# A change to a kernel

A Trainium2 kernel in Tile. Each change is traced through the code before it is run; then its result is given, and at the end why.

## The inputs

From the reference program:

~~~python
D_MODEL = 1024
BATCH = 1
SEQ = 1024
DEPTH = 1
CHUNK = 64
PLE_DIM = 256
D_FF = 2816
NORM_EPS = 1e-6
S5_WIDTH = 512
S5_GROUP = 16
S5_GROUPS = S5_WIDTH // S5_GROUP
S5_STATE = 64
S5_DT_MIN = 1e-3
S5_DT_MAX = 1e-1
HG_HEADS = 8
HG_EXPAND = 128
HG_WIDTH = HG_HEADS * HG_EXPAND
N_BRANCHES = 2
IN_SPLITS = (S5_WIDTH, HG_WIDTH, HG_WIDTH, HG_WIDTH, HG_WIDTH, D_MODEL, D_MODEL)
IN_COLS = S5_WIDTH + 4 * HG_WIDTH + N_BRANCHES * D_MODEL
kernel_name = 'hybrid_s5_hgrn2_macaron_block'
_first_inputs = setup_inputs
_narrow_inputs = setup_inputs
~~~

The reference program's inputs, by name, type and shape:

~~~text
x: float32 [1, 1024, 1024]
p: float32 [1, 1, 1024, 256]
ffn1_norm: float32 [1, 1024]
ffn1_w_gate: float32 [1, 1024, 2816]
ffn1_w_up: float32 [1, 1024, 2816]
ffn1_w_down: float32 [1, 2816, 1024]
mix_norm: float32 [1, 1024]
w_in: float32 [1, 1024, 6656]
s5_lam_re: float32 [1, 32, 64]
s5_lam_im: float32 [1, 32, 64]
s5_log_dt: float32 [1, 32]
s5_b_re: float32 [1, 32, 64, 16]
s5_b_im: float32 [1, 32, 64, 16]
s5_c_re: float32 [1, 32, 16, 64]
s5_c_im: float32 [1, 32, 16, 64]
s5_d: float32 [1, 512]
s5_glu_val: float32 [1, 512, 1024]
s5_glu_gate: float32 [1, 512, 1024]
hg_lower_bound: float32 [2, 1024]
hg_out_norm: float32 [1, 1024]
hg_w_out: float32 [1, 1024, 1024]
w_merge_out: float32 [1, 1024, 1024]
ffn2_norm: float32 [1, 1024]
ffn2_w_gate: float32 [1, 1024, 2816]
ffn2_w_up: float32 [1, 1024, 2816]
ffn2_w_down: float32 [1, 2816, 1024]
ple_norm: float32 [1, 1024]
ple_w_gate: float32 [1, 1024, 1024]
ple_w_proj: float32 [1, 256, 1024]
final_norm: float32 [1024]
~~~

## The kernel

This version passes the check below. Parts that the changes do not touch are left out, as marked.

~~~python
import concourse.bass as bass
import concourse.tile as tile
from concourse import mybir
from concourse._compat import with_exitstack
F32 = mybir.dt.float32
F32R = mybir.dt.float32r
I32 = mybir.dt.int32
AF = mybir.ActivationFunctionType
ALU = mybir.AluOpType
P = 128
D = 1024
L = 1024
HALF = 512
KB = D // P
# ... lines 15 to 25 left out
SC = 16
HEADS = 8
HC = 128
NHC = L // HC
# ... lines 30 to 38 left out
class Weights:
    def __init__(self, tc, ctx, raw_bufs, hl_bufs):
        self.nc = tc.nc
        self.raw = ctx.enter_context(tc.tile_pool(name="wraw", bufs=raw_bufs))
        self.hl = ctx.enter_context(tc.tile_pool(name="whl", bufs=hl_bufs))
# ... lines 44 to 49 left out
    def _make(self, key, src):
        nc = self.nc
        raw = self.raw.tile([P, 1024], F32, tag="raw", name="wraw")
        nc.sync.dma_start(out=raw, in_=src)
        hi = self.hl.tile([P, 1024], F32R, tag="hi", name="whi")
        lo = self.hl.tile([P, 1024], F32R, tag="lo", name="wlo")
# ... lines 56 to 62 left out
    def get(self, key):
        while key not in self.made:
            assert len(self.made) < self.depth, key
            self._make(*self.order[self.pos])
            self.pos += 1
        return self.made[key]
    def done(self, *keys):
        for k in keys:
            del self.made[k]
        self.ahead()
class Block:
    def __init__(self, ctx, tc, io):
        self.tc = tc
        self.nc = nc = tc.nc
        self.io = io
        E = ctx.enter_context
        self.const = E(tc.tile_pool(name="const", bufs=1))
        self.ps = E(tc.tile_pool(name="ps", bufs=1, space=bass.MemoryType.PSUM))
        self.main = E(tc.tile_pool(name="main", bufs=1))
        self.dram = E(tc.tile_pool(name="dram", bufs=1, space=bass.MemoryType.DRAM))
        self.r1 = self.main.tile([P, 16, HALF], F32, name="r1")
        self.xh = self.main.tile([P, 16, HALF], F32R, name="xh")
        self.xl = self.main.tile([P, 16, HALF], F32R, name="xl")
        self.tmp = E(tc.tile_pool(name="tmp", bufs=8))
        self.w = Weights(tc, ctx, 3, 4)
        self.queue = []
        self.waiting = []
        c = self.const
        self.ones = c.tile([P, P], F32, name="ones")
        nc.vector.memset(self.ones, 1.0)
        self.rs = c.tile([P, 2, HALF], F32, name="rs")
        self.rst = c.tile([P, KB], F32, name="rst")
        self.gain = {}
    def load_consts(self):
        nc, c, io = self.nc, self.const, self.io
        for n in ["ffn1_norm", "mix_norm", "ffn2_norm", "ple_norm", "final_norm", "hg_out_norm"]:
            t = c.tile([P, KB], F32, name="g_" + n)
            nc.scalar.dma_start(out=t, in_=io[n])
            self.gain[n] = t
        self.ident = c.tile([P, P], F32, name="ident")
        nc.scalar.dma_start(out=self.ident, in_=io["c_ident"])
        self.masks = c.tile([P, 7, 64], F32, name="masks")
        nc.scalar.dma_start(out=self.masks, in_=io["c_mask"])
    def psum(self):
        return self.ps.tile([P, HALF], F32, tag="mm", name="mm", bufs=4)
    def aux(self):
        return self.ps.tile([P, HALF], F32, tag="aux", name="aux", bufs=4)
    def t(self):
        return self.tmp.tile([P, HALF], F32, tag="t", name="t")
    def tick(self):
        q = self.queue
        if q and isinstance(q[0], int):
            q[0] -= 1
# ... lines 116 to 122 stand in the diff
        for w in self.waiting:
            w[0] -= 1
        ready = [w for w in self.waiting if w[0] <= 0]
# ... lines 126 to 135 stand in the diff
    def split(self, i, src, lo_engine):
# ... lines 137 to 159 stand in the diff
        for k, x in blocks or [(k, k) for k in range(KB)]:
            c = slice(k * P, (k + 1) * P)
            i = 2 * x + h
            pairs.append((hi[:, c], lo[:, c], self.xh[:, i, :], self.xl[:, i, :]))
        self.mm3(ps, pairs, ticks=ticks)
        return ps
    def rsqrt_mean(self, out, ssum, n, tile=None):
        nc = self.nc
        tile = tile or self.t
        m, q, y = tile(), tile(), out
        nc.vector.tensor_scalar(out=m, in0=ssum, scalar1=1.0 / n, scalar2=EPS, op0=ALU.mult, op1=ALU.add)
        nc.vector.tensor_scalar(out=y.bitcast(I32), in0=m.bitcast(I32), scalar1=-0.5, scalar2=1597463007.0,
                                op0=ALU.mult, op1=ALU.add)
        for _ in range(3):
            nc.vector.tensor_tensor(out=q, in0=y, in1=y, op=ALU.mult)
            nc.vector.scalar_tensor_tensor(out=q, in0=q, scalar=-0.5, in1=m, op0=ALU.mult, op1=ALU.mult)
            nc.vector.scalar_tensor_tensor(out=y, in0=q, scalar=1.5, in1=y, op0=ALU.add, op1=ALU.mult)
    def sumsq_step(self, accs, j, h):
        nc = self.nc
        if j == 0:
            accs[h] = self.t()
            nc.scalar.activation(accs[h], self.hsrc(j, h), AF.Square)
        else:
            sq = self.t()
            nc.scalar.activation(sq, self.hsrc(j, h), AF.Square)
            nc.gpsimd.tensor_tensor(out=accs[h], in0=accs[h], in1=sq, op=ALU.add)
    def norm_rs(self, h, acc, out=None):
        ps = self.aux()
        self.nc.tensor.matmul(ps, self.ones, acc, start=True, stop=True)
        self.rsqrt_mean(self.rs[:, h, :], ps, D)
    def norm_x(self, j, h, gain):
        g = self.gain[gain][:, j:j + 1]
        i = 2 * j + h
        self.nc.scalar.activation(self.xh[:, i, :], self.hsrc(j, h), AF.Copy, scale=g)
        self.nc.vector.scalar_tensor_tensor(out=self.xl[:, i, :], in0=self.hsrc(j, h), scalar=g,
                                            in1=self.xh[:, i, :].bitcast(F32), op0=ALU.mult, op1=ALU.subtract)
    def units(self, unit, name, first=0, last=0, mid=None, end=None):
        def group(js):
            for h in range(2):
                for j in js:
                    unit(j, h)
                    if h:
                        self.w.done((name, j))
# ... lines 203 to 210 left out
    def ffn_plan(self, name):
        groups = [list(range(s, min(NF, s + GROUP))) for s in range(0, NF, GROUP)]
        io = self.io
        order = []
        for gi, g in enumerate(groups):
            for i, f in enumerate(g):
                order += [((name, "g", f), io[name + "_w_gate"][f]), ((name, "u", f), io[name + "_w_up"][f])]
                if gi and i == 0:
                    order += [((name, "d", q), io[name + "_w_down"][q]) for q in groups[gi - 1]]
        order += [((name, "d", f), io[name + "_w_down"][f]) for f in groups[-1]]
        self.w.plan(order)
        return groups
    def ffn(self, name, groups, apool, between=None, finish=None):
        nc, w = self.nc, self.w
        act = {}
        def gate_up(f, h):
            pg = self.proj((name, "g", f), h)
            pu = self.proj((name, "u", f), h)
            rs = self.rs[:, h, :]
            sg = self.t()
            nc.vector.tensor_tensor(out=sg, in0=pg, in1=rs, op=ALU.mult)
            nc.scalar.activation(sg, sg, AF.Silu)
            a = self.t()
            nc.vector.tensor_tensor(out=a, in0=pu, in1=rs, op=ALU.mult)
            nc.vector.tensor_tensor(out=a, in0=a, in1=sg, op=ALU.mult)
            ah, al = act[f]
            nc.scalar.activation(ah[:, h, :], a, AF.Copy)
            nc.vector.tensor_tensor(out=al[:, h, :], in0=a, in1=ah[:, h, :].bitcast(F32), op=ALU.subtract)
        def down(g, h, each=None):
            for j in range(KB):
                ps = self.psum()
                c = slice(j * P, (j + 1) * P)
                pairs = []
                for f in g:
                    hi, lo = w.get((name, "d", f))
                    pairs.append((hi[:, c], lo[:, c], act[f][0][:, h, :], act[f][1][:, h, :]))
                self.mm3(ps, pairs)
                dst = self.hsrc(j, h)
                nc.vector.scalar_tensor_tensor(out=dst, in0=ps, scalar=0.5, in1=dst, op0=ALU.mult, op1=ALU.add)
                if each:
                    each(j, h)
        for gi, g in enumerate(groups):
            for f in g:
                act[f] = (apool.tile([P, 2, HALF], F32R, tag="ah", name="ah"),
                          apool.tile([P, 2, HALF], F32R, tag="al", name="al"))
            for i, f in enumerate(g):
                for h in range(2):
                    gate_up(f, h)
                w.done((name, "g", f), (name, "u", f))
                if gi and i == 0:
# ... lines 261 to 268 stand in the diff
    def exp_small(self, pool, out, x, shape, tag):
        v = self.nc.vector
        n = pool.tile(shape, F32, name=tag + "n")
# ... lines 272 to 274 left out
        v.tensor_scalar(out=n, in0=r, scalar1=LOG2E, scalar2=MAGIC, op0=ALU.mult, op1=ALU.add)
        v.tensor_scalar(out=n, in0=n, scalar1=MAGIC, scalar2=None, op0=ALU.subtract)
        v.scalar_tensor_tensor(out=r, in0=n, scalar=-LN2_HI, in1=r, op0=ALU.mult, op1=ALU.add)
        v.scalar_tensor_tensor(out=r, in0=n, scalar=-LN2_LO, in1=r, op0=ALU.mult, op1=ALU.add)
        v.tensor_scalar(out=out, in0=r, scalar1=EXP_C[0], scalar2=EXP_C[1], op0=ALU.mult, op1=ALU.add)
        for c in EXP_C[2:]:
            v.tensor_tensor(out=out, in0=out, in1=r, op=ALU.mult)
            v.tensor_scalar(out=out, in0=out, scalar1=c, scalar2=None, op0=ALU.add)
        v.tensor_scalar(out=n1, in0=n, scalar1=0.5, scalar2=MAGIC, op0=ALU.mult, op1=ALU.add)
        v.tensor_scalar(out=n1, in0=n1, scalar1=MAGIC, scalar2=None, op0=ALU.subtract)
        v.tensor_tensor(out=n, in0=n, in1=n1, op=ALU.subtract)
        for e in (n1, n):
            v.tensor_scalar(out=e, in0=e, scalar1=127.0, scalar2=8388608.0, op0=ALU.add, op1=ALU.mult)
            v.tensor_copy(out=r.bitcast(I32), in_=e)
            v.tensor_tensor(out=out, in0=out, in1=r, op=ALU.mult)
    def lower_bound(self, p):
# ... lines 291 to 294 left out
        raw = p.tile([P, 2, HEADS], F32, name="lbraw")
        nc.sync.dma_start(out=raw, in_=self.io["hg_lower_bound"])
# ... lines 297 to 302 left out
        v.tensor_tensor(out=m, in0=e[:, 0, :], in1=e[:, 1, :], op=ALU.add)
        v.reciprocal(out=m, in_=m)
        v.tensor_tensor(out=self.lb, in0=e[:, 0, :], in1=m, op=ALU.mult)
        v.tensor_scalar(out=self.lb1, in0=self.lb, scalar1=-1.0, scalar2=1.0, op0=ALU.mult, op1=ALU.add)
    def cmul(self, pool, ore, oim, are, aim, bre, bim, shape):
# ... lines 308 to 315 left out
        v.tensor_tensor(out=oim, in0=oim, in1=t, op=ALU.add)
    def s5_params(self, pool):
        nc, io, c = self.nc, self.io, self.const
# ... lines 319 to 322 left out
        nc.sync.dma_start(out=lre, in_=io["s5_lam_re"])
        nc.sync.dma_start(out=lim, in_=io["s5_lam_im"])
        nc.sync.dma_start(out=a, in_=io["s5_log_dt"])
# ... lines 326 to 333 left out
        for out, shift in ((sn, 0.0), (cs, 0.25)):
            v.tensor_scalar(out=b, in0=a, scalar1=INV_2PI, scalar2=shift, op0=ALU.mult, op1=ALU.add)
            v.tensor_scalar(out=b, in0=b, scalar1=MAGIC, scalar2=MAGIC, op0=ALU.add, op1=ALU.subtract)
            v.tensor_copy(out=d, in_=a)
            for piece in TWO_PI:
                v.scalar_tensor_tensor(out=d, in0=b, scalar=-piece, in1=d, op0=ALU.mult, op1=ALU.add)
            if shift:
# ... lines 341 to 346 stand in the diff
        v.tensor_tensor(out=self.pim[1], in0=er, in1=sn, op=ALU.mult)
# ... lines 348 to 353 stand in the diff
        v.tensor_tensor(out=a, in0=a, in1=lre, op=ALU.max)
        v.tensor_scalar(out=b, in0=lim, scalar1=-1.0, scalar2=None, op0=ALU.mult)
        v.tensor_tensor(out=b, in0=b, in1=lim, op=ALU.max)
# ... lines 357 to 362 left out
        v.tensor_tensor(out=d, in0=d, in1=er, op=ALU.add)
# ... lines 364 to 384 left out
        nc.sync.dma_start(out=self.d5, in_=io["s5_d"])
# ... lines 386 to 388 left out
    def s5_mats(self, pool, b):
        nc, io = self.nc, self.io
# ... lines 391 to 395 left out
        for dst, n in ((c1, "s5_c1"), (c2, "s5_c2"), (b1, "s5_b1"), (b2, "s5_b2")):
            nc.sync.dma_start(out=dst, in_=io[n][:, gs, :])
# ... lines 398 to 428 left out
        ps = self.aux()
        for g in range(4):
            nc.tensor.transpose(ps[:, g * P:(g + 1) * P], pw[:, g, :, :].rearrange("p a b -> p (a b)"), self.ident)
        pt = self.t()
        nc.scalar.activation(pt, ps, AF.Copy)
        nc.sync.dma_start(out=self.pd[b], in_=pt.rearrange("p (g q) -> p g q", g=4))
        ps = self.aux()
# ... lines 436 to 438 left out
        kt = self.t()
        k4 = kt[0:GH, :].rearrange("p (g q) -> p g q", g=4)
        nc.scalar.activation(kt[0:GH, :], ps[0:GH, :], AF.Copy)
        dd = t("s5dd", [GH, 4, GH])
        v.tensor_tensor(out=dd, in0=self.d5[:, gs].unsqueeze(2).broadcast_to([GH, 4, GH]),
                        in1=self.ident[0:GH, 0:GH].unsqueeze(1).broadcast_to([GH, 4, GH]), op=ALU.mult)
        v.tensor_tensor(out=k4[:, :, 0:GH], in0=k4[:, :, 0:GH], in1=dd, op=ALU.add)
        nc.sync.dma_start(out=self.kd[:, gs, :], in_=k4)
    def s5_input(self):
# ... lines 448 to 450 left out
        for j in range(4):
            for h in range(2):
                ps = self.proj(("s5in", j), h)
                u = self.t()
                nc.vector.tensor_tensor(out=u.rearrange("p (s c) -> p c s", s=T5),
                                        in0=ps.rearrange("p (c s) -> p c s", s=T5),
                                        in1=self.rs[:, h, :].rearrange("p (c s) -> p c s", s=T5), op=ALU.mult)
                nc.sync.dma_start(out=self.su[j, :, :, h * HN:(h + 1) * HN],
                                  in_=u.rearrange("p (s c) -> p s c", s=T5))
            self.w.done(("s5in", j))
    def s5_steps(self, pool):
# ... lines 462 to 464 left out
        mm = self.r1[:, 8:16, :].rearrange("p b (g c) -> p (b g) c", g=4)
# ... lines 466 to 468 left out
        NS = NCH // SC
        r4 = xr.rearrange("p g (a i) -> p g a i", i=NS)
        i4 = xi.rearrange("p g (a i) -> p g a i", i=NS)
        steps = []
        def load():
            nc.gpsimd.memset(mm, 0.0)
            nc.vector.memset(xs[:, :, 0:1], 0.0)
            for s in range(T5):
                nc.sync.dma_start(out=u2[16 * s:16 * s + 16, :, :],
# ... lines 478 to 484 stand in the diff
            ps = self.aux()
            for g in range(4):
                nc.tensor.matmul(ps[:, g * P:(g + 1) * P], pt[:, g, :], u2[:, 4 * b + g, :], start=True, stop=True)
            p4 = ps.rearrange("p (a two c) -> p a two c", two=2, c=NCH)
            gp = slice(2 * b, 2 * b + 2)
            for gl in range(2):
                rows = slice(64 * gl, 64 * gl + 64)
                nc.scalar.activation(xr[rows, gp, :], p4[0:64, :, gl, :], AF.Copy)
                nc.scalar.activation(xi[rows, gp, :], p4[64:128, :, gl, :], AF.Copy)
        for b in range(8):
            steps.append(lambda b=b: feed(b))
        def madd(dre, dim, sre, sim, lre, lim, shape):
# ... lines 497 to 509 left out
            v.tensor_tensor(out=dre, in0=dre, in1=p1, op=ALU.add)
            v.tensor_tensor(out=dre, in0=dre, in1=p2, op=ALU.subtract)
            v.tensor_tensor(out=dim, in0=dim, in1=p3, op=ALU.add)
            v.tensor_tensor(out=dim, in0=dim, in1=p4, op=ALU.add)
        GP = G // 2
        def local(i):
            s = [P, GP, SC]
            bc = lambda x: x[:, 1, :].unsqueeze(2).broadcast_to(s)
# ... lines 518 to 530 stand in the diff
            bc = lambda x: x[:, i + 1, gs].unsqueeze(2).broadcast_to(s)
            madd(r4[:, gs, 1:, i], i4[:, gs, 1:, i], r4[:, gs, 0:SC - 1, NS - 1], i4[:, gs, 0:SC - 1, NS - 1],
                 bc(self.chr), bc(self.chi), s)
        def stack(b):
            gp = slice(2 * b, 2 * b + 2)
            x4 = xs.rearrange("p (a two) c -> p a two c", two=2)
            for gl in range(2):
                rows = slice(64 * gl, 64 * gl + 64)
                nc.scalar.activation(x4[0:64, gp, gl, 1:NCH], xr[rows, gp, 0:NCH - 1], AF.Copy)
                nc.scalar.activation(x4[64:128, gp, gl, 1:NCH], xi[rows, gp, 0:NCH - 1], AF.Copy)
        def outp(b):
            qt = pool.tile([P, 4, P], F32, tag="s5mat", name="s5qt", bufs=3)
            nc.sync.dma_start(out=qt, in_=self.qd[b])
            ps = self.aux()
            for g in range(4):
                o = ps[:, g * P:(g + 1) * P]
                nc.tensor.matmul(o, mm[:, 4 * b + g, :], u2[:, 4 * b + g, :], start=True, stop=False)
                nc.tensor.matmul(o, qt[:, g, :], xs[:, 4 * b + g, :], start=False, stop=True)
# ... lines 549 to 560 stand in the diff
                nc.sync.dma_start(out=self.sy.rearrange("j p s c -> (j p) s c")[:, s, :].rearrange(
                    "(g h) c -> h g c", h=GH), in_=u2[16 * s:16 * s + 16, :, :])
        steps.append(store)
        return steps
    def hg_setup(self, pool):
# ... lines 566 to 573 left out
        self.hsmall = pool.tile([P, HALF], F32, name="hsmall")
        self.hss = pool.tile([P, NHC], F32, name="hss")
        self.hrs = pool.tile([P, NHC], F32, name="hrs")
        self.small = pool
# ... lines 578 to 590 stand in the diff
        nc.scalar.activation(s1, z, AF.Sigmoid)
        nc.vector.tensor_scalar(out=self.hf[:, cols], in0=s1, scalar1=self.lb1[:, j:j + 1],
                                scalar2=self.lb[:, j:j + 1], op0=ALU.mult, op1=ALU.add)
        nc.scalar.activation(s2, z, AF.Sigmoid, scale=-1.0)
        nc.vector.tensor_scalar(out=self.hk[j % 2][:, cols], in0=s2, scalar1=self.lb1[:, j:j + 1],
# ... lines 596 to 602 stand in the diff
        nc.vector.tensor_tensor(out=self.hsrc(j, h), in0=s1, in1=z, op=ALU.mult)
    def hg_v(self, pr):
        nc = self.nc
        wa, wb = self.w.get(("va", pr)), self.w.get(("vb", pr))
        for t2 in range(NHC // 2):
            ps = self.psum()
            for q in range(2):
                tb = 2 * t2 + q
                h, o = tb // 4, (tb % 4) * P
                pairs = []
                for k in range(KB):
# ... lines 614 to 621 stand in the diff
                                     ps[:, q * 256:(q + 1) * 256], AF.Copy, scale=self.rst[:, tb:tb + 1])
    def hg_steps(self, j):
# ... lines 624 to 628 left out
        steps = []
        def level(li):
            h = LEVELS[li]
            nb = L // (2 * h)
            T = st["T"]
            for half in range(2):
                ps = self.aux()
                for c in range(4):
                    cc = slice((4 * half + c) * HC, (4 * half + c + 1) * HC)
                    nc.tensor.matmul(ps[:, c * HC:(c + 1) * HC], K[:, cc], Q[:, cc], start=True, stop=True)
                src = ps.rearrange("p (c b i) -> p c b i", c=4, i=2 * h)[:, :, :, h:2 * h]
                dst = self.hs[:, half * HALF:(half + 1) * HALF].rearrange(
                    "p (c b i) -> p c b i", c=4, i=2 * h)[:, :, :, h:2 * h]
                m = self.masks[:, li, :].bitcast(I32).rearrange("p (b i) -> p b i", i=h)
                m = m.unsqueeze(1).broadcast_to([P, 4, HC // (2 * h), h])
                v.copy_predicated(out=dst, mask=m, data=src)
            q3 = Q[:, 0:L].rearrange("p (b i) -> p b i", i=2 * h)[:, :, h:2 * h]
            k3 = K.rearrange("p (b i) -> p b i", i=2 * h)[:, :, 0:h]
            t3 = T[:, 0:2 * nb].rearrange("p (b two) -> p b two", two=2)
            te = t3[:, :, 0].unsqueeze(2).broadcast_to([P, nb, h])
            to = t3[:, :, 1].unsqueeze(2).broadcast_to([P, nb, h])
            v.tensor_tensor(out=q3, in0=q3, in1=te, op=ALU.mult)
            v.tensor_tensor(out=k3, in0=k3, in1=to, op=ALU.mult)
            if li == 0:
                T2 = self.t()
            elif li == 1:
                st["small"] = self.hsmall
                st["off"] = 0
            if li >= 1:
                T2 = st["small"][:, st["off"]:st["off"] + nb]
                st["off"] += nb
# ... lines 660 to 666 stand in the diff
                for c in range(4):
# ... lines 668 to 674 stand in the diff
                ps = self.aux()
                for c in range(4):
                    nc.tensor.matmul(ps[:, c * HC:(c + 1) * HC], self.hkt[:, 4 * half + c, :],
                                     self.hv[:, 4 * half + c, hd, :], start=True, stop=True)
                for c in range(4):
                    cc = 4 * half + c
                    o = ps[:, c * HC:(c + 1) * HC]
                    if cc == 0:
                        v.tensor_copy(out=self.hst[:, 1, :], in_=o)
# ... lines 684 to 690 stand in the diff
            for half in range(2):
                ps = self.aux()
                st["o"].append(ps)
                for c in range(4):
                    cc = 4 * half + c
                    cols = slice(cc * HC, (cc + 1) * HC)
                    o = ps[:, c * HC:(c + 1) * HC]
                    nc.tensor.matmul(o, self.hs[:, cols], self.hv[:, cc, hd, :], start=True, stop=cc == 0)
                    if cc:
                        nc.tensor.matmul(o, Q[:, cols], self.hst[:, cc, :], start=False, stop=True)
                if half == 0:
                    nc.tensor.matmul(ps[0:1, 0:HC], Q[:, L:L + 1], self.hst[:, NHC, :], start=True, stop=True)
                sq = self.t()
                nc.scalar.activation(sq, ps, AF.Square)
                v.reduce_sum(out=ss[:, 4 * half:4 * half + 4], in_=sq.rearrange("p (c v) -> p c v", c=4),
                             axis=mybir.AxisListType.X)
            rs = self.hrs
            self.rsqrt_mean(rs, ss, HC, lambda: self.small.tile([P, NHC], F32, tag="q", name="q", bufs=2))
            st["on"] = []
            for half in range(2):
                on = self.t()
                v.tensor_tensor(out=on.rearrange("p (c v) -> p c v", c=4),
# ... lines 713 to 719 stand in the diff
            for half in range(2):
                ps = self.aux()
                for c in range(4):
                    cc = slice(c * HC, (c + 1) * HC)
                    nc.tensor.transpose(ps[:, cc], st["on"][half][:, cc], self.ident)
                pieces = [(O[:, 0:HALF - 1], ps[:, 1:HALF]), (O[:, L - 1:L], ps[:, 0:1])] if half == 0 else [
                    (O[:, HALF - 1:L - 1], ps)]
                for o, p in pieces:
                    v.scalar_tensor_tensor(out=o, in0=p, scalar=g, in1=o, op0=ALU.mult, op1=ALU.mult)
        steps.append(back)
        return steps
    def mixer_plan(self):
        io = self.io
        o = [(("s5in", j), io["w_in"][j]) for j in range(4)]
        o += [(("ga", j), io["w_in"][36 + j]) for j in range(8)]
        o += [(("gb", j), io["w_in"][44 + j]) for j in range(8)]
        for pr in range(4):
            for j in (2 * pr, 2 * pr + 1):
                o += [(("q", j), io["w_in"][4 + j]), (("f", j), io["w_in"][12 + j]), (("gg", j), io["w_in"][28 + j])]
                if j == 2 * pr:
                    o += [(("va", pr), io["w_i"][2 * pr]), (("vb", pr), io["w_i"][2 * pr + 1])]
        o += [(("glu", j), io["s5_glu"][j]) for j in range(8)]
        o += [(("out", j), io["hg_w_out"][j]) for j in range(8)]
        o += [(("mrg", j), io["w_merge_out"][j]) for j in range(8)]
        self.w.plan(o)
    def rs_columns(self):
        nc = self.nc
        for h in range(2):
            ps = self.aux()
            for c in range(4):
                nc.tensor.transpose(ps[:, c * P:(c + 1) * P], self.rs[:, h, c * P:(c + 1) * P], self.ident)
            nc.vector.tensor_copy(out=self.rst[:, 4 * h:4 * h + 4],
                                  in_=ps.rearrange("p (c q) -> p c q", c=4)[:, :, 0])
    def mixer(self):
# ... lines 754 to 756 left out
        self.sa = self.dram.tile([8, 2, P, HALF], F32, name="sig_a")
        self.sb = self.dram.tile([8, 2, P, HALF], F32, name="sig_b")
        with self.tc.tile_pool(name="s5", bufs=1) as pool:
# ... lines 760 to 766 stand in the diff
                    nc.sync.dma_start(out=dst[j, h], in_=s)
                self.units(unit, n)
            self.flush()
        self.rs_columns()
        with self.tc.tile_pool(name="hg", bufs=1) as pool:
            self.hg_setup(pool)
            for j in range(HEADS):
                for key, fn in (("q", self.hg_q), ("f", self.hg_f), ("gg", self.hg_g)):
                    for h in range(2):
                        fn(j, h)
                        if key == "gg" and j == HEADS - 1:
                            self.glu_split(h)
# ... lines 779 to 786 stand in the diff
            self.glu()
            self.flush()
        return self.merge()
    def glu_load(self):
        self.yraw = []
        for j in range(4):
# ... lines 793 to 795 left out
            self.yraw.append(raw)
    def glu_split(self, h):
        nc = self.nc
        for j in range(4):
            hi, lo = self.xh[:, 2 * j + h, :], self.xl[:, 2 * j + h, :]
            hi3 = hi.rearrange("p (c s) -> p c s", s=T5)
            lo3 = lo.rearrange("p (c s) -> p c s", s=T5)
            for q in range(2):
                src = self.yraw[j][q].rearrange("p (s c) -> p c s", s=4)[:, h * 64:(h + 1) * 64, :]
                s = slice(4 * q, 4 * q + 4)
                nc.scalar.activation(hi3[:, :, s], src, AF.Copy)
                nc.vector.tensor_tensor(out=lo3[:, :, s], in0=src, in1=hi3[:, :, s].bitcast(F32), op=ALU.subtract)
    def glu(self):
        nc, w = self.nc, self.w
        v = nc.vector
        self.ma = self.dram.tile([8, 2, P, HALF], F32, name="mix_a")
# ... lines 812 to 819 stand in the diff
            v.tensor_tensor(out=s, in0=s, in1=sa, op=ALU.mult)
            nc.sync.dma_start(out=self.ma[j, h], in_=s)
# ... lines 822 to 825 left out
        self.units(unit, "glu", first=2, last=3, mid=lambda: (self.flush(), early(), self.out_split(0)))
# ... lines 827 to 831 left out
    def merge(self):
# ... lines 833 to 835 left out
        with self.tc.tile_pool(name="mx", bufs=1) as pool:
            mx = pool.tile([P, 16, HALF], F32, name="mx")
            def out(j, h):
# ... lines 839 to 841 left out
                ps = self.proj(("out", j), h, xmap)
                m = mx[:, 2 * j + h, :]
                v.tensor_tensor(out=m, in0=sb, in1=ps, op=ALU.mult)
                v.tensor_tensor(out=m, in0=m, in1=ma, op=ALU.add)
# ... lines 846 to 852 left out
            self.units(out, "out", first=2, last=2, mid=lambda: (reload(), mixed(0)))
            mixed(1)
        accs = [None, None]
        def unit(j, h):
            ps = self.proj(("mrg", j), h)
            d = self.hsrc(j, h)
            v.tensor_tensor(out=d, in0=d, in1=ps, op=ALU.add)
            self.sumsq_step(accs, j, h)
        def done(h):
            self.after(2 - h, lambda: self.norm_rs(h, accs[h]))
            for j in range(8):
                self.norm_x(j, h, "ffn2_norm")
        self.units(unit, "mrg", first=2, last=2, mid=lambda: done(0))
        done(1)
# ... lines 867 to 879 stand in the diff
            raw = self.w.raw.tile([P, 1024], F32, tag="raw", name="praw")
            nc.sync.dma_start(out=raw, in_=self.io["p"][k])
            nc.scalar.activation(self.ph[:, k, :], raw, AF.Copy)
            nc.vector.tensor_tensor(out=self.pl[:, k, :], in0=raw, in1=self.ph[:, k, :].bitcast(F32), op=ALU.subtract)
    def ple(self):
        nc, w = self.nc, self.w
        v = nc.vector
# ... lines 887 to 900 stand in the diff
                c = slice((2 * (j % 4) + k) * P, (2 * (j % 4) + k + 1) * P)
                pairs.append((whi[:, c], wlo[:, c], self.ph[:, k, cols], self.pl[:, k, cols]))
            self.mm3(ps, pairs)
            s = self.t()[:, 0:n]
            v.tensor_tensor(out=s, in0=pg, in1=self.rs[:, h, a:b], op=ALU.mult)
            nc.scalar.activation(s, s, AF.Sigmoid)
            v.tensor_tensor(out=s, in0=s, in1=ps, op=ALU.mult)
# ... lines 908 to 952 stand in the diff
    b = Block(ctx, tc, io)
    b.load_consts()
    g1 = b.ffn_plan("ffn1")
    b.w.get(("ffn1", "g", 0))
    for h in range(2):
        for j in range(KB):
            nc.sync.dma_start(out=b.hsrc(j, h), in_=io["x"][j, :, h * HALF:(h + 1) * HALF])
        if h == 0:
            b.w.get(("ffn1", "u", 0))
# ... lines 962 to 964 left out
    b.ple_plan()
    accs = [None, None]
# ... lines 967 to 974 stand in the diff
        def each(j, h):
            b.norm_x(j, h, gain)
            b.sumsq_step(accs, j, h)
# ... lines 978 to 992 stand in the diff
        b.ffn("ffn2", g2, apool, None, finish("ple_norm", False))
    with tc.tile_pool(name="ple", bufs=1) as pool:
        b.ple_load(pool)
        b.ple()
_INS = ["x", "p", "ffn1_norm", "ffn1_w_gate", "ffn1_w_up", "ffn1_w_down", "mix_norm", "w_in", "w_i",
        "s5_lam_re", "s5_lam_im", "s5_log_dt", "s5_b1", "s5_b2", "s5_c1", "s5_c2", "s5_d", "s5_glu",
        "hg_lower_bound", "hg_out_norm", "hg_w_out", "w_merge_out", "ffn2_norm", "ffn2_w_gate", "ffn2_w_up",
        "ffn2_w_down", "ple_norm", "ple_w_gate", "ple_w_proj", "final_norm", "c_ident", "c_mask"]
def layout(np, a):
# ... lines 1002 to 1005 left out
    def col(g):
        return c(g.reshape(-1, P).T)
    r = {"x": c(a["x"][0].T).reshape(KB, P, L), "p": c(a["p"][0, 0].T).reshape(2, P, L)}
    for f in ("ffn1", "ffn2"):
        r[f + "_w_gate"] = units(a[f + "_w_gate"][0])
        r[f + "_w_up"] = units(a[f + "_w_up"][0])
        r[f + "_w_down"] = c(a[f + "_w_down"][0]).reshape(NF, P, D)
    for n in ("ffn1_norm", "mix_norm", "hg_out_norm", "ffn2_norm", "ple_norm"):
        r[n] = col(a[n][0])
    r["final_norm"] = col(a["final_norm"])
# ... lines 1016 to 1030 left out
    gv, gg = units(a["s5_glu_val"][0]), units(a["s5_glu_gate"][0])
    r["s5_glu"] = c(np.concatenate([gv, gg], axis=2))
# ... lines 1033 to 1035 left out
    r["ple_w_gate"] = units(a["ple_w_gate"][0])
    wp = a["ple_w_proj"][0].reshape(2, P, 2, 4, P)
    r["ple_w_proj"] = c(wp.transpose(2, 1, 3, 0, 4)).reshape(2, P, 1024)
# ... lines 1039 to 1045 left out
def kernel(**inputs):
# ... lines 1047 to 1051 left out
    io, feed = {}, {}
    for n in _INS:
        a = np.ascontiguousarray(arrays[n])
        feed[f"in_{n}_dram"] = a
        io[n] = nc.dram_tensor(f"in_{n}_dram", a.shape, mybir.dt.from_np(a.dtype), kind="ExternalInput").ap()
    io["out"] = nc.dram_tensor("out_0_dram", (KB, P, L), F32, kind="ExternalOutput").ap()
# ... lines 1058 to 1062 left out
~~~

## The check

Each version is built for the chip and then run in the instruction-level simulator with its race detector on. The run must end, and the outputs must be finite and agree with the reference within bounds. A version can fail by a data race, a semaphore race, a deadlock, NaN or inf, wrong values, a read of memory that it has not written, or a refusal by the build. The simulator fills memory that was never written with NaN and refuses most reads of bytes that still belong to an earlier tile. Tile gives a tile its slot at its first write; tiles of one tag take their slots in the order in which the code first writes them, while other ready work may be reordered; a deadlock over slots is found when the kernel is built.

## Change 1, to the kernel above

~~~diff
--- before.py
+++ after.py
@@ -116,7 +116,9 @@
             if q[0] <= 0:
                 q.pop(0)
         elif q:
-            q.pop(0)()
+            f = q.pop(0)
+            if not isinstance(f, str):
+                f()
     def after(self, n, fn):
         self.waiting.append([n, fn])
     def passed(self):
@@ -126,10 +128,14 @@
         self.waiting = [w for w in self.waiting if w[0] > 0]
         for _, fn in ready:
             fn()
-    def flush(self):
+    def flush(self, upto=None):
+        if upto and upto not in self.queue:
+            return
         while self.queue:
             f = self.queue.pop(0)
-            if not isinstance(f, int):
+            if f == upto:
+                return
+            if callable(f):
                 f()
     def hsrc(self, j, h):
         return self.r1[:, 2 * j + h, :]
@@ -137,23 +143,17 @@
         self.nc.scalar.activation(self.xh[:, i, :], src, AF.Copy)
         lo_engine.tensor_tensor(out=self.xl[:, i, :], in0=src,
                                 in1=self.xh[:, i, :].bitcast(F32), op=ALU.subtract)
-    def mm3(self, ps, pairs, start=True, stop=True, ticks=False):
+    def mm3(self, ps, pairs, start=True, stop=True, ticks=0):
         nc = self.nc
         n = len(pairs)
-        for i, (ah, al, bh, bl) in enumerate(pairs):
-            nc.tensor.matmul(ps, ah, bh, start=start and i == 0, stop=False)
-        if ticks:
-            self.tick()
-        for i, (ah, al, bh, bl) in enumerate(pairs):
-            nc.tensor.matmul(ps, ah, bl, start=False, stop=False)
-        if ticks:
-            self.tick()
-        for i, (ah, al, bh, bl) in enumerate(pairs):
-            nc.tensor.matmul(ps, al, bh, start=False, stop=stop and i == n - 1)
-        if ticks:
-            self.tick()
+        for p in range(3):
+            for i, (ah, al, bh, bl) in enumerate(pairs):
+                nc.tensor.matmul(ps, al if p == 2 else ah, bl if p == 1 else bh, start=start and p == 0 and i == 0,
+                                 stop=stop and p == 2 and i == n - 1)
+                if ticks and (i + 1) % ticks == 0:
+                    self.tick()
         self.passed()
-    def proj(self, key, h, blocks=None, ticks=False):
+    def proj(self, key, h, blocks=None, ticks=0):
         hi, lo = self.w.get(key)
         ps = self.psum()
         pairs = []
@@ -261,8 +261,8 @@
                     for h in range(2):
                         down(groups[gi - 1], h)
                     w.done(*[(name, "d", q) for q in groups[gi - 1]])
-            if between:
-                between(gi)
+                if between:
+                    between(f)
         for h in range(2):
             down(groups[-1], h, finish)
         w.done(*[(name, "d", q) for q in groups[-1]])
@@ -341,6 +341,7 @@
                 v.tensor_scalar(out=d, in0=d, scalar1=1.5707963267948966, scalar2=None, op0=ALU.add)
             v.tensor_scalar(out=d, in0=d, scalar1=3.1415925, scalar2=-3.1415925, op0=ALU.min, op1=ALU.max)
             nc.scalar.activation(out, d, AF.Sin)
+        yield
         self.pre = [None] + [tl("s5pr%d" % i) for i in range(1, T5 + 1)]
         self.pim = [None] + [tl("s5pi%d" % i) for i in range(1, T5 + 1)]
         v.tensor_tensor(out=self.pre[1], in0=er, in1=cs, op=ALU.mult)
@@ -348,6 +349,7 @@
         for i in range(2, T5 + 1):
             self.cmul(pool, self.pre[i], self.pim[i], self.pre[i // 2], self.pim[i // 2],
                       self.pre[i - i // 2], self.pim[i - i // 2], SH)
+        yield
         wr, wi = tl("s5wr"), tl("s5wi")
         sc, nr, ni = tl("s5sc"), tl("s5nr"), tl("s5ni")
         v.tensor_scalar(out=a, in0=lre, scalar1=-1.0, scalar2=None, op0=ALU.mult)
@@ -478,7 +480,7 @@
                                   in_=self.su.rearrange("j p s c -> (j p) s c")[:, s, :].rearrange(
                                       "(g h) c -> h g c", h=GH))
                 nc.sync.dma_start(out=mm[16 * s:16 * s + 16, :, 16 * s:P], in_=self.kd[:, :, 0:P - 16 * s])
-        steps += [load, 10]
+        steps += [load, 24]
         def feed(b):
             pt = pool.tile([P, 4, P], F32, tag="s5mat", name="s5pt", bufs=3)
             nc.sync.dma_start(out=pt, in_=self.pd[b])
@@ -518,13 +520,13 @@
             madd(r4[:, :, :, i], i4[:, :, :, i], r4[:, :, :, i - 1], i4[:, :, :, i - 1],
                  bc(self.chr), bc(self.chi), s)
         for i in range(1, NS):
-            steps += [lambda i=i: local(i), 1]
+            steps += [lambda i=i: local(i), 3]
         def carry(a0, a1):
             for a in range(a0, a1):
                 madd(r4[:, :, a, NS - 1], i4[:, :, a, NS - 1], r4[:, :, a - 1, NS - 1], i4[:, :, a - 1, NS - 1],
                      self.chr[:, NS, :], self.chi[:, NS, :], [P, GP])
         for a in range(1, SC, 5):
-            steps += [lambda a=a: carry(a, min(SC, a + 5)), 2]
+            steps += [lambda a=a: carry(a, min(SC, a + 5)), 6]
         def spread(g0, i):
             s = [P, 8, SC - 1]
             gs = slice(g0, g0 + 8)
@@ -549,12 +551,12 @@
             nc.scalar.activation(self.r1[:, b, :], ps, AF.Gelu_apprx_tanh)
         for g0 in (0, 8):
             for i in range(NS - 1):
-                steps.append(lambda g0=g0, i=i: spread(g0, i))
+                steps += [lambda g0=g0, i=i: spread(g0, i), 1]
             for b in range(g0 // 2, g0 // 2 + 4):
                 steps.append(lambda b=b: stack(b))
-        steps.append(3)
+        steps.append(6)
         for b in range(8):
-            steps.append(lambda b=b: outp(b))
+            steps += [lambda b=b: outp(b), 1]
         def store():
             self.sy = self.dram.tile([4, P, T5, NCH], F32, name="s5y_d")
             for s in range(T5):
@@ -578,13 +580,13 @@
         nc.vector.memset(self.hs, 0.0)
         for q in self.hq:
             nc.vector.memset(q, 0.0)
-    def hg_q(self, j, h, ticks=True):
-        ps = self.proj(("q", j), h, ticks=ticks)
+    def hg_q(self, j, h):
+        ps = self.proj(("q", j), h, ticks=4)
         self.nc.vector.scalar_tensor_tensor(out=self.hq[j % 2][:, 1 + h * HALF:1 + (h + 1) * HALF], in0=ps,
                                             scalar=QSCALE, in1=self.rs[:, h, :], op0=ALU.mult, op1=ALU.mult)
     def hg_f(self, j, h):
         nc = self.nc
-        ps = self.proj(("f", j), h, ticks=True)
+        ps = self.proj(("f", j), h, ticks=4)
         cols = slice(h * HALF, (h + 1) * HALF)
         z, s1, s2 = self.t(), self.t(), self.t()
         nc.vector.tensor_tensor(out=z, in0=ps, in1=self.rs[:, h, :], op=ALU.mult)
@@ -596,7 +598,7 @@
                                 scalar2=None, op0=ALU.mult)
     def hg_g(self, j, h):
         nc = self.nc
-        ps = self.proj(("gg", j), h, ticks=True)
+        ps = self.proj(("gg", j), h, ticks=4)
         z, s1 = self.t(), self.t()
         nc.vector.tensor_tensor(out=z, in0=ps, in1=self.rs[:, h, :], op=ALU.mult)
         nc.scalar.activation(s1, z, AF.Sigmoid)
@@ -614,8 +616,7 @@
                     hi, lo = (wa, wb)[k // 4]
                     c = slice((k % 4) * 256, (k % 4) * 256 + 256)
                     pairs.append((self.xh[:, 2 * k + h, o:o + P], self.xl[:, 2 * k + h, o:o + P], hi[:, c], lo[:, c]))
-                self.mm3(ps[:, q * 256:(q + 1) * 256], pairs)
-                self.tick()
+                self.mm3(ps[:, q * 256:(q + 1) * 256], pairs, ticks=8)
             for q in range(2):
                 tb = 2 * t2 + q
                 nc.scalar.activation(self.hv[:, tb, :, :].rearrange("p b c -> p (b c)"),
@@ -660,7 +661,7 @@
             v.tensor_tensor(out=T2[:, 0:nb], in0=t3[:, :, 0], in1=t3[:, :, 1], op=ALU.mult)
             st["T"] = T2
         for li in range(7):
-            steps.append(lambda li=li: level(li))
+            steps += [lambda li=li: level(li), 2]
         def kt():
             for half in range(2):
                 ps = self.aux()
@@ -668,7 +669,7 @@
                     cc = slice((4 * half + c) * HC, (4 * half + c + 1) * HC)
                     nc.tensor.transpose(ps[:, c * HC:(c + 1) * HC], K[:, cc], self.ident)
                 nc.scalar.activation(self.hkt[:, 4 * half:4 * half + 4, :].rearrange("p a b -> p (a b)"), ps, AF.Copy)
-        steps.append(kt)
+        steps += [kt, 2]
         def state():
             T = st["T"]
             for half in range(2):
@@ -684,7 +685,7 @@
                     else:
                         v.scalar_tensor_tensor(out=self.hst[:, cc + 1, :], in0=self.hst[:, cc, :],
                                                scalar=T[:, cc:cc + 1], in1=o, op0=ALU.mult, op1=ALU.add)
-        steps.append(state)
+        steps += [state, 3]
         def outp():
             st["o"] = []
             ss = self.hss
@@ -713,7 +714,7 @@
                                 in0=st["o"][half].rearrange("p (c v) -> p c v", c=4),
                                 in1=rs[:, 4 * half:4 * half + 4].unsqueeze(2).broadcast_to([P, 4, HC]), op=ALU.mult)
                 st["on"].append(on)
-        steps += [outp, 1]
+        steps += [outp, "v%d" % j, 6]
         def back():
             O = self.r1[:, 2 * j:2 * j + 2, :].rearrange("p a b -> p (a b)")
             g = self.gain["hg_out_norm"][:, j:j + 1]
@@ -760,7 +761,7 @@
             self.queue = self.s5_steps(pool)
             for n, dst in (("ga", self.sa), ("gb", self.sb)):
                 def unit(j, h):
-                    ps = self.proj((n, j), h, ticks=True)
+                    ps = self.proj((n, j), h, ticks=4)
                     s = self.t()
                     v.tensor_tensor(out=s, in0=ps, in1=self.rs[:, h, :], op=ALU.mult)
                     nc.scalar.activation(s, s, AF.Sigmoid)
@@ -779,8 +780,9 @@
                     w.done((key, j))
                     if key == "f" and j == HEADS - 1:
                         self.glu_load()
-                self.flush()
-                self.queue = self.hg_steps(j)
+                if j % 2 == 0:
+                    self.flush("v%d" % (j - 1))
+                self.queue += self.hg_steps(j)
                 if j % 2 == 0:
                     self.hg_v(j // 2)
                     w.done(("va", j // 2), ("vb", j // 2))
@@ -812,8 +814,8 @@
         def unit(j, h):
             sa = self.t()
             nc.sync.dma_start(out=sa, in_=self.sa[j, h])
-            pv = self.proj(("glu", j), h, [(k, k) for k in range(4)], ticks=True)
-            pg = self.proj(("glu", j), h, [(4 + k, k) for k in range(4)], ticks=True)
+            pv = self.proj(("glu", j), h, [(k, k) for k in range(4)], ticks=4)
+            pg = self.proj(("glu", j), h, [(4 + k, k) for k in range(4)], ticks=4)
             s = self.t()
             nc.scalar.activation(s, pg, AF.Sigmoid)
             v.tensor_tensor(out=s, in0=s, in1=pv, op=ALU.mult)
@@ -867,13 +869,16 @@
     def ple_plan(self):
         io = self.io
         o = []
-        for j in range(8):
-            if j % 4 == 0:
-                o.append((("proj", j // 4), io["ple_w_proj"][j // 4]))
-            o.append((("ple", j), io["ple_w_gate"][j]))
+        for r in range(2):
+            for j in range(8):
+                if j % 4 == 0:
+                    o.append((("proj", r, j // 4), io["ple_w_proj"][j // 4]))
+                o.append((("ple", r, j), io["ple_w_gate"][j]))
         self.w.plan(o)
     def ple_load(self, pool):
         nc = self.nc
+        self.ple_pool = pool
+        self.accs = pool.tile([P, 2, HALF], F32, name="accs")
         self.ph = pool.tile([P, 2, L], F32R, name="ph")
         self.pl = pool.tile([P, 2, L], F32R, name="pl")
         for k in range(2):
@@ -887,14 +892,14 @@
         io = self.io
         accs = {}
         pieces = [(0, 0, HALF), (1, 0, 256), (1, 256, HALF)]
-        def unit(j, piece):
-            h, a, b = pieces[piece] if isinstance(piece, int) else piece
+        def unit(r, j, piece):
+            h, a, b = pieces[piece]
             n = b - a
-            whi, wlo = w.get(("proj", j // 4))
+            whi, wlo = w.get(("proj", r, j // 4))
+            hi, lo = w.get(("ple", r, j))
             pg, ps = self.psum()[:, 0:n], self.psum()[:, 0:n]
-            hi, lo = w.get(("ple", j))
             self.mm3(pg, [(hi[:, k * P:(k + 1) * P], lo[:, k * P:(k + 1) * P],
-                           self.xh[:, 2 * k + h, a:b], self.xl[:, 2 * k + h, a:b]) for k in range(KB)])
+                           self.xh[:, 2 * k + h, a:b], self.xl[:, 2 * k + h, a:b]) for k in range(KB)], ticks=8)
             cols = slice(h * HALF + a, h * HALF + b)
             pairs = []
             for k in range(2):
@@ -908,45 +913,55 @@
             d = self.hsrc(j, h)[:, a:b]
             v.tensor_tensor(out=d, in0=d, in1=s, op=ALU.add)
             if j == 0:
-                if h not in accs:
-                    accs[h] = self.t()
-                nc.scalar.activation(accs[h][:, a:b], d, AF.Square)
+                accs[piece] = self.accs[:, h, a:b]
+                nc.scalar.activation(accs[piece], d, AF.Square)
             else:
                 sq = self.t()[:, 0:n]
                 nc.scalar.activation(sq, d, AF.Square)
-                e = nc.gpsimd if j < 6 else v
-                e.tensor_tensor(out=accs[h][:, a:b], in0=accs[h][:, a:b], in1=sq, op=ALU.add)
+                e = v if j == 7 else nc.gpsimd
+                e.tensor_tensor(out=accs[piece], in0=accs[piece], in1=sq, op=ALU.add)
         def final(piece):
             h, a, b = pieces[piece]
             n = b - a
-            ps = self.aux()[:, 0:n]
-            nc.tensor.matmul(ps, self.ones, accs[h][:, a:b], start=True, stop=True)
-            rs = self.t()[:, 0:n]
-            self.rsqrt_mean(rs, ps, D, lambda: self.t()[:, 0:n])
-            g = self.gain["final_norm"]
-            for j in range(KB):
+            nb = n // P
+            rs = self.ple_pool.tile([P, n], F32, tag="frs%d" % piece, name="frs")
+            cols = iter([self.ple_pool.tile([P, nb], F32, tag="f%d_%d" % (piece, i), name="fc") for i in range(3)])
+            def factors():
+                ps = self.aux()
+                for c in range(nb):
+                    nc.tensor.matmul(ps[:, c:c + 1], accs[piece][:, c * P:(c + 1) * P], self.ones[:, 0:1],
+                                     start=True, stop=True)
+                col = next(cols)
+                self.rsqrt_mean(col, ps[:, 0:nb], D, lambda: next(cols))
+                ps = self.aux()
+                for c in range(nb):
+                    dg = self.t()[:, 0:P]
+                    v.tensor_scalar(out=dg, in0=self.ident, scalar1=col[:, c:c + 1], scalar2=None, op0=ALU.mult)
+                    nc.tensor.matmul(ps[:, c * P:(c + 1) * P], self.ones, dg, start=True, stop=True)
+                nc.scalar.activation(rs, ps[:, 0:n], AF.Copy)
+            def apply(j):
+                g = self.gain["final_norm"][:, j:j + 1]
                 o = self.t()[:, 0:n]
                 d = self.hsrc(j, h)[:, a:b]
-                if j % 3 == 2:
-                    nc.scalar.activation(d, d, AF.Copy, scale=g[:, j:j + 1])
+                if j % 4 == 1:
+                    nc.scalar.activation(d, d, AF.Copy, scale=g)
                     nc.gpsimd.tensor_tensor(out=o, in0=d, in1=rs, op=ALU.mult)
                 else:
-                    v.scalar_tensor_tensor(out=o, in0=d, scalar=g[:, j:j + 1], in1=rs, op0=ALU.mult, op1=ALU.mult)
+                    v.scalar_tensor_tensor(out=o, in0=d, scalar=g, in1=rs, op0=ALU.mult, op1=ALU.mult)
                 nc.sync.dma_start(out=io["out"][j, :, h * HALF + a:h * HALF + b], in_=o)
-        last = 3
-        for j in range(8 - last):
-            unit(j, (0, 0, HALF))
-            unit(j, (1, 0, HALF))
-            w.done(("ple", j))
-            if j == 3:
-                w.done(("proj", 0))
-        for piece in range(3):
-            for j in range(8 - last, 8):
-                unit(j, piece)
-                if j == 8 - last and piece:
-                    final(piece - 1)
-        final(2)
-        w.done(("proj", 1), *[("ple", j) for j in range(8 - last, 8)])
+            return [factors] + [lambda j=j: apply(j) for j in range(KB)]
+        for r, ps in ((0, (0, 1)), (1, (2,))):
+            if r:
+                self.queue = [2] + final(0) + final(1)
+            for j in range(8):
+                for piece in ps:
+                    unit(r, j, piece)
+                w.done(("ple", r, j))
+                if j % 4 == 3:
+                    w.done(("proj", r, j // 4))
+        self.flush()
+        for f in final(2):
+            f()
 @with_exitstack
 def tile_block(ctx, tc, io):
     nc = tc.nc
@@ -967,8 +982,9 @@
     for h in range(2):
         for j in range(KB):
             b.norm_x(j, h, "ffn1_norm")
+        for j in range(KB):
             b.sumsq_step(accs, j, h)
-        b.after(1 + h, lambda h=h: b.norm_rs(h, accs[h]))
+        b.after(1 + 2 * h, lambda h=h: b.norm_rs(h, accs[h]))
     b.hd = b.dram.tile([8, 2, P, HALF], F32, name="h_spill")
     def finish(gain, spill):
         accs = [None, None]
@@ -978,15 +994,17 @@
             if spill:
                 nc.sync.dma_start(out=b.hd[j, h], in_=b.hsrc(j, h))
             if j == KB - 1:
-                b.after(5 if h == 0 else 1, lambda: b.norm_rs(h, accs[h]))
+                b.after(5 if h == 0 else 2, lambda: b.norm_rs(h, accs[h]))
         return each
     with tc.tile_pool(name="prm", bufs=1) as prm, tc.tile_pool(name="act", bufs=4) as apool:
-        def between(gi):
-            if gi == 1:
+        params = b.s5_params(prm)
+        def between(f):
+            if f == 1:
                 b.lower_bound(prm)
-                b.s5_params(prm)
-            elif 2 <= gi < 10:
-                b.s5_mats(prm, gi - 2)
+            elif 2 <= f < 5:
+                next(params, None)
+            elif f >= 6 and f % 2 == 0 and f < 22:
+                b.s5_mats(prm, f // 2 - 3)
         b.ffn("ffn1", g1, apool, between, finish("mix_norm", True))
     b.mixer()
     with tc.tile_pool(name="act2", bufs=4) as apool:
~~~

### Trace

1. Hunks in order.
- `tick`/`flush`: string markers are skipped; `flush(upto)` stops at a marker.
- `mm3`/`proj`: `ticks` becomes a period in matmuls.
- `ffn`: `between(f)` moves inside the `f` loop.
- `s5_params`: becomes a generator with two `yield`s.
- `s5_steps`: longer delays (24, 3, 6, 1, 6, 1).
- `hg_q/f/g`: `ticks=4`; `hg_v`: `ticks=8`.
- `hg_steps`: delays of 2, 2, 3, 6 and marker `"v%d"`; tags "t", "aux".
- mixer: `ga/gb` `ticks=4`; the per-head `flush()` becomes `flush("v..")` on even j; the queue is appended to.
- `glu`: `ticks=4`.
- `ple_plan/ple_load/ple`: two rounds, `self.accs`, new `final` with `factors`/`apply`; tags "aux", "t", `frs`, `f%d_%d`.
- `tile_block`: `after` counts, new `between`.

2. `mm3`. Passes are ah·bh, ah·bl, al·bh, as before; `start` sits on p=0,i=0 and `stop` on p=2,i=n-1. Ticks: 8 pairs with `ticks=4` give 6, with `ticks=8` give 3, 4 pairs with `ticks=4` give 3. Matmuls issued from a tick write "aux" tiles, never the open "mm" bank, so the accumulation is intact.

3. `between`. NF = 2816/128 = 22. f=1 runs `lower_bound`; f=2,3,4 make three `next` calls, and the third runs from the second `yield` to the end. f=6,8..20 give b=0..7, all after f=4. The lifetimes of generator locals in `prm` lie in omitted lines.

4. `after`. With `1 + 2*h`: h=0 fires after the first `mm3` (pg of f=0,h=0), before `rs` is read. h=1 fires after the third `mm3` (pg of h=1); the read `in1=rs` follows the fourth. In `finish`, count 2 for h=1: `s5_input` reads `rs[:,1]` after its second `proj`, whose `passed()` fires it. In `ple`, `unit(0,0,0)` has two `mm3`, so h=1 fires before `unit(0,0,1)` reads it. On the way into `s5_input`, `accs[1]` in "t" stays held across one unit with 1 allocation, under 8 slots.

5. HG queue, tick count. One head's queue is 7×(1+2) + kt 3 + state 4 + outp 1 + marker 1 + 6 + back 1 = 37 ticks. A head's projections give 6×6 = 36 ticks; `hg_v` gives 8×3 = 24.
- j=0: `flush("v-1")` returns at once. `hg_v` consumes 24: seven levels, kt, its delay. Left: state,3,outp,v0,6,back = 13.
- j=1: q h0 runs state, outp, marker; q h1 the delay; f h0 tick 1 runs back(0). Then steps(1) are queued.
- j=2: 36 ticks consume all but back(1). v1 is gone, so the flush returns. `hg_v(1)` tick 1 runs back(1); 23 more give seven levels of head 2, kt and one delay tick. Left 14.
- j=3: outp(2) at tick 6, back(2) at tick 14 (f h0). The pattern repeats for j=4..7.

6. Is `hq`/`hk[j%2]` overwritten early? Head 0's last Q read (outp) falls in j=1; head 1's falls in j=2 (tick 29), and buffer 1 is next written at j=3. `hv` is overwritten by `hg_v(1)` after outp(1), and `hg_v(2)` after outp(3). Both orders hold.

7. Is `self.hf` overwritten early? It carries no head index. Level 0 of an odd head now runs at tick 1 of the next head's q, before `hg_f` at tick 13 onward; `level(1)` reads `T2 = self.t()` from level 0 and later levels read `hsmall`. The old code had the same offset for odd heads with one tick per level, and now level 0 is at tick 1, level 1 at tick 4, both inside q h0, so `hf` is read before line `out=self.hf[:, cols]`. The binding of `st["T"]` is in omitted lines.

8. "t" slots across outp→back. `st["on"]` holds 2 tiles of 8. Head 1: outp at tick 29 (gg h0), back at `hg_v`. Between: z,s1 of gg h0 and of gg h1, 4 tiles, each released by its own ops. Head 2: outp at tick 6, back at tick 14 inside `proj` of f h0, before `z, s1, s2`; no allocation between. Head 7: queued after j=7 and run in `glu`, where `glu_load` may hold tiles whose pool is in omitted lines. In `glu` each unit gives 6 ticks and takes `sa`, `s`; 8 ticks between outp and back span about 4 more tiles, so on0, on1 plus those total about 6 of 8. The `mid` flush comes at a point set by omitted lines of `units`.

9. back(j) against the gate. back(1) runs after `hg_g(1)` wrote `hsrc(1,h)` in j=1; back(7) runs in `glu`, and `flush()` in `mid` precedes `out_split(0)`. `glu_split` touches `xh/xl`, which the queued steps do not read.

10. S5 queue. Ticks: 32 units × 6 = 192. Queue: 25 + 8 + local 4(NS−1) + 21 + spreads 4(NS−1) + 8 + 6 + 16 + 1; with NCH=128, NS=8 this is 141. Order is unchanged and `flush()` follows. `u2`, `xs` and `mm` are persistent.

11. PLE weights. Pool "hi" has 4 slots. Order: proj0, ple0..3, proj1, ple4..7, then again. In use at once: one proj and one ple, and `done(("proj", r, 0))` at j=3 precedes the first use of proj1. Keys match `get`. Prefetch depth is in omitted lines; two keys in use fit 4 slots.

12. PLE round 1. `final(0)+final(1)` is 18 items plus `[2]` = 20 ticks; 8 units × 3 = 24 ticks cover it. `accs[0]`, `accs[1]` are complete after round 0 j=7; `Square` at j=0 writes `accs[:,h,a:b]` first for each piece. `apply` scales `hsrc(j,h)[:,a:b]` in place for pieces 0 and 1, disjoint from piece 2's columns 256:512 of h=1. `xh/xl` are untouched.

13. `factors`. Matmul lhsT `accs[piece][:, c*P:(c+1)*P]` [128,128] with rhs `ones[:,0:1]` gives [128,1]: per-token sums. Each has `start=True, stop=True` into column c of one bank. The Trainium skill (PSUM — Partial Sum Buffer) states that `first_mm` clears bits, not data, so earlier columns survive. Only `ps[:, 0:nb]` is read. `cols` supplies col, m, q: three tiles, three `next` calls. `dg[k,n] = ident[k,n]·col[k]`; `ones.T @ dg` gives `col[n]` on all partitions, token c·128+n. `rs` reads `ps[:,0:n]`, all written (nb·128 = n). Operands are fp32 on both sides; the gpsimd `tensor_tensor` reads `d`, `rs` in SBUF only. Is a one-column fp32 matmul legal? The kernel has a 1-partition output already, and the Trainium skill does not say a single column is refused; the output is a 4-byte aligned fp32 slice within one bank.

14. Slots in `factors`. It runs mid-`pg` with no "t" tile held by `unit` (`s`, `sq` come after); 4 `dg` tiles fit 8; 2 of 4 aux tiles. ple pool growth: accs 4 KiB, frs 2+1+1 KiB, small columns, about 24.3 KiB total, against `act2` at 8×4 = 32 KiB freed before it.

15. Weighing. No fault follows from the printed lines. The riskiest new access is the deferred head queue against `hv` and "t" slots, closed by `self.flush("v%d" % (j - 1))` and the tick count; next is the one-column matmul, and a slot deadlock around `glu` that omitted lines decide. The forecast is a pass.

Verdict before the run: it passes the check (chance of passing: 66 in 100).

### Result

The version passed the check.

## Why change 1 passed

A near version deadlocked:

~~~text
DeadlockException: Deadlock detected!
Tile fq_18920 (needed by I-18924, InstTensorScalarPtr from kernel.py::171) is waiting for a slot of tag 'fq' (without tag= or offset=, a tile's tag is its name) of pool 'ple' (bufs=1); all of that tag's slots are held by fq_18921.
Tile whi_19074 (needed by I-19076, InstActivation from kernel.py::56) is waiting for a slot of tag 'hi' of pool 'whl' (bufs=4); all of that tag's slots are held by whi_18705, whi_18883, whi_18962, whi_19018.
[cut]
~~~

From that version to this one:

~~~diff
--- before.py
+++ after.py
@@ -925,5 +925,6 @@
             n = b - a
             nb = n // P
-            rs = self.ple_pool.tile([P, n], F32, name="frs")
+            rs = self.ple_pool.tile([P, n], F32, tag="frs%d" % piece, name="frs")
+            cols = iter([self.ple_pool.tile([P, nb], F32, tag="f%d_%d" % (piece, i), name="fc") for i in range(3)])
             def factors():
                 ps = self.aux()
@@ -931,7 +932,6 @@
                     nc.tensor.matmul(ps[:, c:c + 1], accs[piece][:, c * P:(c + 1) * P], self.ones[:, 0:1],
                                      start=True, stop=True)
-                tiny = lambda: self.ple_pool.tile([P, nb], F32, name="fq")
-                col = tiny()
-                self.rsqrt_mean(col, ps[:, 0:nb], D, tiny)
+                col = next(cols)
+                self.rsqrt_mean(col, ps[:, 0:nb], D, lambda: next(cols))
                 ps = self.aux()
                 for c in range(nb):
~~~

The tightest place is `rsqrt_mean` inside the new `factors`. It writes `m` first, then `out=y.bitcast(I32), in0=m.bitcast(I32)`, and each of its three iterations uses `y`, `q` and `m`, so three tiles are live at once. The pool is `tc.tile_pool(name="ple", bufs=1)`, one slot per tag.

The deciding rule comes from the message and the check: without `tag=` or `offset=` a tile's tag is its name, and a tile takes its slot at its first write. In the near version `tiny` named all three tiles "fq". `col` was created first but written second. So `fq_18921`, the next tile created and hence `m`, held the only slot, while I-18924, the write of `y`, waited for it on behalf of `fq_18920`. The slot frees only after the reads of `m`, and that write is one of them. The `whi_19074` wait is likely a consequence. A deadlock found at build gives no program.

This version keeps it right with `tag="f%d_%d" % (piece, i)`: three tags per piece, nine in all. The other callers of `rsqrt_mean` were already protected: `norm_rs` draws `m` and `q` from `self.t` (`bufs=8`), the head step uses `tag="q"` with `bufs=2`, and both write a separate output tile. Whether a shared "frs" tag alone would fail: not run. The pass settles nothing about the chip.

The trace in hindsight. No single step decided it. Step 13 counted "three tiles, three `next` calls" but never tested their tags against `bufs=1`, and step 15 ranked the risk elsewhere. Steps 5, 10 and 12 recount correctly (37, 141, 20 of 24 ticks). By step 5's count the marker is gone at every `flush("v%d" % (j - 1))`, so the tick count alone orders `hv`.

Step 14 is false in "runs mid-`pg`": `factors` runs at ticks 3 and 12, after the last matmul of `pg`.

Steps 3, 7, 8, 10 and 11 rested on left-out lines; step 13 closed the one-column matmul on an absent rule. The result settles that matmul and the `glu` slot doubt, for build and simulator only.

To carry over. When a change hands a helper a new tile factory, count the tiles the helper keeps live at once, its output included, and compare that count with the slots of each tag. In a `bufs=1` SBUF pool, tiles with one name and no `tag=`, `offset=` or `bufs=` of their own share one slot.
